# A change to a kernel

A Trainium2 kernel in raw Bass. Each change is traced through the code before it is run; then its result is given, and at the end why.

## The inputs

From the reference program:

~~~python
D_MODEL = 1024
BATCH = 1
SEQ = 512
DEPTH = 1
GRID_W = 64
CTX_LEN = 256
N_MIXERS = 4
N_MOD = 6
EPS = 1e-6
FFN_HIDDEN = -(-8 * D_MODEL // (3 * 256)) * 256
GLA_HEADS = 4
GLA_QK = D_MODEL // 2
GLA_VD = D_MODEL
GLA_DK = GLA_QK // GLA_HEADS
GLA_DV = GLA_VD // GLA_HEADS
GLA_RANK = 16
GLA_GATE_NORM = 16.0
GLA_CHUNK = 64
GLA_IN = 2 * GLA_QK + GLA_VD + D_MODEL + 2 * GLA_RANK
HY_SHORT = 3
HY_BANDS = 16
HY_EMB = 1 + 2 * HY_BANDS
HY_FILTER_DIM = 64
HY_DECAY_TARGET = 1e-2
HY_FAST_DECAY = 0.3
HY_SLOW_DECAY = 1.5
ML_HEADS = 4
ML_INNER = 2 * D_MODEL
ML_DH = ML_INNER // ML_HEADS
ML_BLOCK = 4
ML_NBLOCKS = ML_INNER // ML_BLOCK
ML_CONV = 3
ML_CHUNK = 64
S5_GROUP = 16
S5_GROUPS = D_MODEL // S5_GROUP
S5_STATE = 64
S5_DT_MIN = 1e-3
S5_DT_MAX = 1e-1
N_GLA = (DEPTH + 3) // N_MIXERS
N_HY = (DEPTH + 2) // N_MIXERS
N_ML = (DEPTH + 1) // N_MIXERS
N_S5 = DEPTH // N_MIXERS
MIX_WIDTH = D_MODEL
POOL_WIDTH = MIX_WIDTH // 2
POOL_WINDOWS = (2, 4, 8, 16)
RET_HEADS = 4
def setup_inputs(seed=0):
    out = dict(first_inputs(seed))
    for name, value in second_inputs(seed + 1).items():
        if name != "x":
            out[name + "_2"] = value
    return out
def setup_inputs(seed=0):
    import zlib
    import numpy as np
    out = dict(_drawn_inputs(seed))
    spreads = {}
    factors = {'gla_norm_g': 5.065,
     'ffn1_norm_2': 3.046,
     'pool_scale_2': 2.761,
     'ret_norm_2': 4.333,
     'ffn2_norm_2': 3.824}
    for name, (base, spread) in spreads.items():
        noise = np.random.default_rng([zlib.crc32(name.encode()), seed]).standard_normal(out[name].shape)
        drawn = base * np.exp(spread * noise) if base else spread * noise
        out[name] = jnp.asarray(drawn.astype(out[name].dtype))
    for name, factor in factors.items():
        out[name] = (out[name] * factor).astype(out[name].dtype)
    return out
~~~

## The kernel

This version passes the check below. Parts that the changes do not touch are left out, as marked.

~~~python
from contextlib import ExitStack, contextmanager
import numpy as np
import concourse.bass as bass
from concourse import mybir
ALU = mybir.AluOpType
ACT = mybir.ActivationFunctionType
F32 = mybir.dt.float32
F32R = mybir.dt.float32r
U32 = mybir.dt.uint32
P = 128
D = 1024
T = 512
TC = 256
KD = D // P
F = 2816
KF = F // P
UC = 256
CPU = UC // P
# ... lines 19 to 24 left out
NCH = T // CHUNK
# ... lines 26 to 33 left out
for _name, _w in (("c", 2 * KD), ("mod_b", 6 * KD), ("norm_g", 4 * KD), ("b_gate", 2 * HG), ("gla_g", 2),
                  ("ffn1_g", KD), ("mix_g", KD), ("pool_scale", 4), ("ret_g", 4), ("ffn2_g", KD),
                  ("final_g", KD)):
    COLS[_name] = _n
    _n += _w
NCOLS = _n
GATE_ORDER = [d * HG + h for h in range(HG) for d in range(2)]
class Counts:
    def __init__(self, eng):
        self.eng, self.n, self.i, self.per = eng, {}, None, {}
    def expect(self, sem, more=1):
        self.n[sem] = self.n.get(sem, 0) + more
    def has(self, sem):
        return self.n.get(sem, 0) > 0
    def now(self, sem, back=0):
        value = self.n.get(sem, 0) - back
        assert value > 0, str(sem)
        if self.i is not None and self.per.get(sem, 0):
            value = self.i * self.per[sem] + value
        return value
    def next(self, sem, more=1):
        self.expect(sem, more)
        return self.now(sem)
    def upto(self, sem, value):
        self.n[sem] = max(value, self.n.get(sem, 0))
        return self.now(sem)
# ... lines 60 to 66 left out
        for sem, n in self.n.items():
# ... lines 68 to 71 left out
def build(nc, a):
    with ExitStack() as ctx:
        sems = {}
        def sem(name):
            if name not in sems:
                sems[name] = ctx.enter_context(nc.semaphore(name))
            return sems[name]
        top = [256]
        def place(name, shape, dtype=F32, at=None):
            size = int(np.prod(shape[1:])) * 4
            if at is None:
                at = top[0]
                top[0] += (size + 31) // 32 * 32
            assert at + size <= nc.sbuf_usable_end, (name, at, size)
            return nc.alloc_sbuf_tensor_at(name, shape, dtype, offset=at)
        def here(size):
            at = top[0]
            top[0] += size
            return at
        KB = 1024
        base = nc.sbuf_base
        top[0] = (base + 31) // 32 * 32
        w_raw = [place(f"w_raw{s}", [P, KD, UC]) for s in range(2)]
        w_hi = [place(f"w_hi{s}", [P, KD, UC], F32R) for s in range(2)]
        w_lo = [place(f"w_lo{s}", [P, KD, UC], F32R) for s in range(2)]
        mod_raw = place("mod_raw", [P, KD, P])
        xT = place("xT", [P, KD, T])
        act_at = here(32 * KB)
        a_hi = place("a_hi", [P, KD, T], F32R, act_at)
        a_lo = place("a_lo", [P, KD, T], F32R, act_at + 16 * KB)
        y_ffn = place("y_ffn", [P, KD, T], F32, act_at)
# ... lines 103 to 108 stand in the diff
        vc = [place(f"vc{s}", [P, 2, DV], F32, big + (12 + 2 * s) * KB) for s in range(2)]
        qT = place("qT", [P, HG, T], F32, big + 16 * KB)
        v = place("v", [P, PAIRS, D], F32, big + 24 * KB)
# ... lines 112 to 125 left out
        sr = place("sr", [P, KD, T], F32, big + 64 * KB)
# ... lines 127 to 143 left out
        tmp = [place(f"tmp{s}", [P, T]) for s in range(4)]
        col4 = place("col4", [P, 16])
        root4 = place("root4", [P, 16])
# ... lines 147 to 152 stand in the diff
        mod = place("mod", [P, 6 * KD, 2])
        gain = place("gain", [P, 5, KD])
        end16 = place("end16", [P, HG])
        sc = place("sc", [P, KD, 2])
        ident = place("ident", [P, P])
        ones = place("ones", [P, P])
        masks = place("masks", [P, 2, P])
        reset = place("reset", [P, T])
        one = place("one", [P, 1])
        bank = [ctx.enter_context(nc.psum_tensor(f"bank{b}", [P, T], F32)) for b in range(8)]
        ready = [sem(f"bank_ready{b}") for b in range(8)]
        free = [sem(f"bank_free{b}") for b in range(8)]
        raw_loaded = [sem(f"raw_loaded{s}") for s in range(2)]
# ... lines 166 to 171 stand in the diff
        mix_loaded, stored = sem("mix_constants_loaded"), sem("out_stored")
        const_set, silu_c_done, mods_done = sem("constants_set"), sem("silu_c_done"), sem("modulation_done")
        sq_streamed, sq_stream_used = sem("square_streamed"), sem("square_stream_used")
        var_done, root_done, diag_done = sem("mean_square_done"), sem("inverse_root_done"), sem("diagonal_done")
        y_squared, sum_step = sem("y_squared"), sem("square_sum_step")
        y_scaled, x_added = sem("y_scaled"), sem("x_added")
        scaled, norm_hi, norm_lo = sem("norm_scaled"), sem("norm_hi_done"), sem("norm_lo_done")
        silu_done, prod_done, gate_hi, gated = sem("silu_done"), sem("product_done"), sem("gated_hi_done"), sem("gated_done")
        chunk_done, sq_done = sem("chunk_done"), sem("chunk_squared")
        pair_done = [sem(f"column_pair_done{j}") for j in range(2)]
        rank_hi, rank_lo, glr_hi = sem("rank_hi_done"), sem("rank_lo_done"), sem("glr_hi_done")
        act_step, dve_step = sem("act_step"), sem("dve_step")
# ... lines 184 to 194 left out
        sums_ready, roots_ready = sem("square_sums_ready"), sem("roots_spread")
# ... lines 196 to 204 left out
        half_summed, out_done = sem("half_pair_summed"), sem("out_chunk_done")
        def col(name, j=0, n=1):
            return cols[:, COLS[name] + j:COLS[name] + j + n]
        def flat(t):
            return t[:].rearrange("p a b -> p (a b)")
# ... lines 210 to 217 left out
        def _(sp):
            cnt = Counts(sp)
            sp.dma_start(cols[:], a["cols"]).then_inc(cols_loaded, 16)
            sp.dma_start(xT[:], a["x_fm"]).then_inc(x_loaded, 16)
            sp.dma_start(cT[:], a["ctx_fm"]).then_inc(c_loaded, 16)
            sp.dma_start(ident[:], a["ident"]).then_inc(consts_loaded, 16)
            def load(s, src, width=UNIT):
                sp.wait_ge(hi_done[s], cnt.next(hi_done[s]))
                sp.wait_ge(lo_done[s], cnt.next(lo_done[s]))
                sp.dma_start(flat(w_raw[s])[:, 0:width], src).then_inc(raw_loaded[s], 16)
            def load_tile(j):
# ... lines 229 to 245 stand in the diff
                    m = n + 2
                    load(m % 2, a["gla_in"][m] if m < 12 else a["gla_out"][m - 12])
# ... lines 248 to 250 left out
            def ffn(w_in, w_out):
                both = {x[s]: 1 for x in (hi_done, lo_done) for s in range(2)}
                with cnt.loop(F // UC, both) as i:
                    for s in range(2):
                        load(s, w_in[bass.ds(i * 2 + s, 1)].rearrange("u p w -> p (u w)"))
                with cnt.loop(D // UC, {x: 2 for x in both}) as i:
                    for j, (k0, k1) in enumerate(OUT_PARTS):
                        src = w_out[bass.ds(i, 1), :, k0 * UC:k1 * UC].rearrange("u p w -> p (u w)")
                        load(j % 2, src, (k1 - k0) * UC)
            ffn(a["ffn0_in"], a["ffn0_out"])
            ffn(a["ffn1_in"], a["ffn1_out"])
            for n in range(10):
                load(n % 2, a["mix_in"][n])
                if n == 1:
                    sp.wait_ge(chunk_done, 2 * KD)
                    for dst, name in ((trig, "trig"), (decay, "decay"), (pool_w, "pool_w"), (pool_n, "pool_n")):
                        sp.dma_start(dst[:], a[name]).then_inc(mix_loaded, 16)
# ... lines 268 to 270 left out
            for m in range(KD):
                sp.wait_ge(out_done, m + 1)
                sp.dma_start(a["out"][:, m], y_ffn[:, m]).then_inc(stored, 16)
            sp.wait_ge(stored, 16 * KD)
# ... lines 275 to 284 left out
        def _(pe):
            cnt = Counts(pe)
            filled = [False] * 8
            def take(b):
                if filled[b]:
                    pe.wait_ge(free[b], cnt.next(free[b]))
                filled[b] = True
            def mm(out, lhs, rhs, first, last):
                return pe.matmul(out, lhs, rhs, start=first, stop=last, skip_group_check=True)
            def mm3(out, lhs, rhs, first, last):
                mm(out, lhs[0], rhs[0], first, False)
                mm(out, lhs[0], rhs[1], False, False)
# ... lines 297 to 303 stand in the diff
                order = [(k, c) for k in range(KD) for c in range(CPU)] if by_chunk else \
                        [(k, c) for c in range(CPU) for k in range(KD)]
                for k, c in order:
                    if by_chunk is norm_lo and c == 0:
                        pe.wait_ge(norm_lo, cnt.next(norm_lo))
                    if by_chunk is mixed_lo and c == 0 and k >= KD - HR:
                        pe.wait_ge(mixed_lo, cnt.upto(mixed_lo, k + 1))
# ... lines 311 to 316 stand in the diff
                return m
            def broadcast(b, n, diag):
                pe.wait_ge(diag_done, cnt.next(diag_done))
                mm(bank[b][:, 0:n], ones[:], diag[:, 0:n], True, True).then_inc(roots_ready, 1)
            def stats_streamed(b, n):
                for m in range(KD):
                    pe.wait_ge(sq_streamed, cnt.next(sq_streamed))
# ... lines 324 to 336 stand in the diff
            broadcast(6, T, tmp[3])
# ... lines 338 to 350 stand in the diff
                    pe.wait_ge(norm_lo, cnt.next(norm_lo))
                    m = mm3(bank[b][:, 0:n], (wr_hi[:, k], wr_lo[:, k]), (parts[0][:, k], parts[1][:, k]), k == 0, k == KD - 1)
                m.then_inc(glr_ready, 1)
# ... lines 354 to 360 stand in the diff
                        for k in range(KD):
# ... lines 362 to 368 stand in the diff
            pe.wait_ge(free[4], cnt.next(free[4]))
            filled[3] = filled[4] = False
            gla_unit(1, (3, 4), 5)
            pe.wait_ge(rank_lo, 3)
            def gates(i):
                g = GATE_ORDER[i]
                for part, c0, n in ((0, 0, T), (1, T, TC)):
                    x = 3 + 2 * part + i % 2
                    take(x)
                    filled[x] = False
# ... lines 379 to 382 left out
                    mm(bank[x][:, 0:n], wg[:, g * P:(g + 1) * P], glr[:, c0:c0 + n], True, True).then_inc(gates_ready, 1)
# ... lines 384 to 389 left out
            def context_keys(h):
                pe.wait_ge(ctx_key, cnt.next(ctx_key))
                pe.wait_ge(log_gate, cnt.upto(log_gate, 2 * (2 * h + 3) if h < 2 else 16))
                for j in range(4):
                    m = pe.transpose(bank[5][:, j * P:(j + 1) * P], dec_k[0][0][:, j * P:(j + 1) * P], ident[:])
                m.then_inc(ctx_keys_ready, 1)
            def v_unit(h):
                s = h % 2
                context_keys(h)
                if h < 2:
                    gates(4 + 2 * h)
# ... lines 401 to 406 stand in the diff
                            m = mm3(bank[b][:, j * DV:(j + 1) * DV],
# ... lines 408 to 414 stand in the diff
                filled[2] = False
                pe.wait_ge(log_gate, cnt.upto(log_gate, 12 if h == 0 else 16))
                take(6)
                for d in range(2):
                    for t in range(2):
                        m = mm(bank[6][:, d * DV:(d + 1) * DV], dec_k[0][1][:, (2 * d + t) * P:(2 * d + t + 1) * P],
                               vc[h % 2][:, t], t == 0, t == 1)
                m.then_inc(ctx_state_ready, 1)
# ... lines 423 to 430 stand in the diff
            def scores(n):
                qd, kd, ke = dec_k[n % 2]
# ... lines 433 to 439 left out
                for t in range(PAIRS):
                    m = mm(bank[4][:, t * P:(t + 1) * P], kd[:, t * P:(t + 1) * P], qd[:, t * P:(t + 1) * P], True, True)
                m.then_inc(scan_scores, 1)
            def scan(n):
                h, d, g = head_of(n)
                order = range(NCH) if d == 0 else range(NCH)[::-1]
# ... lines 446 to 492 left out
                scan(n)
            pe.wait_ge(o_summed, cnt.next(o_summed, HG))
            for h in range(HG):
                m = token_sums(4, PAIRS * h, tmp[h], T, True, True)
            m.then_inc(sums_ready, 1)
# ... lines 498 to 505 stand in the diff
                stats_streamed(5, T)
                broadcast(5, T, tmp[3])
            pe.wait_ge(sum_step, cnt.next(sum_step, KD))
            for b in range(4):
                take(b)
                filled[b] = False
            double_norm()
            def ffn(final=False):
                def group(by_chunk=None):
                    if cnt.has(silu_done):
                        pe.wait_ge(silu_done, cnt.now(silu_done))
                    unit(0, (0, 1), (a_hi, a_lo), by_chunk, silu_in)
                    cnt.expect(silu_done, CPU)
                    if cnt.has(gated):
                        pe.wait_ge(gated, cnt.now(gated))
                    unit(1, (2, 3), (a_hi, a_lo), None, up_ready)
                    cnt.expect(gated, CPU)
                    filled[0] = filled[1] = filled[2] = filled[3] = False
                def out_body():
                    for j in range(2):
                        pe.wait_ge(pair_done[j], cnt.now(pair_done[j]))
# ... lines 527 to 532 stand in the diff
                                    m = mm3(bank[b][:], weights(s, k - k0, c), (g_hi[:, k], g_lo[:, k]), k == 0, k == KF - 1)
                                if k1 == KF:
                                    m.then_inc(out_ready, 1)
                            if k1 < KF:
                                m.then_inc(unit_used[s], 1)
                        cnt.expect(pair_done[j])
# ... lines 539 to 545 stand in the diff
                    out_body()
                    out_body()
                else:
                    with cnt.loop(2, {lo_done[0]: 4, lo_done[1]: 4, pair_done[0]: 1, pair_done[1]: 1}):
                        out_body()
                pe.wait_ge(pair_done[1], cnt.now(pair_done[1]))
# ... lines 552 to 555 left out
            for n in range(6):
                banks = ((0, 1), (2, 3))[n % 2]
# ... lines 558 to 577 left out
            for g in range(4):
# ... lines 579 to 581 left out
                mm(bank[6][:], pool_w[:, g], pool_u[g][:], True, True).then_inc(pool_mapped, 1)
# ... lines 583 to 642 left out
            for n in range(4):
                for b in range(4):
                    filled[b] = False
                if n >= 2:
                    pe.wait_ge(pair_done[n % 2], cnt.upto(pair_done[n % 2], base[n % 2] + 1))
                unit(n % 2, ((0, 1), (2, 3))[n % 2], (m_hi, m_lo), mixed_lo if n == 0 else None, mix_out)
            for j in range(2):
                pe.wait_ge(pair_done[j], cnt.upto(pair_done[j], base[j] + 2))
# ... lines 651 to 656 left out
        def _(act):
            cnt = Counts(act)
            def split_hi(s):
                act.wait_ge(raw_loaded[s], cnt.next(raw_loaded[s], 16))
                nc.scalar.activation(flat(w_hi[s]), flat(w_raw[s]), ACT.Copy).then_inc(hi_done[s], 1)
            def stream_squares(src, n, summed=False):
                for m in range(KD):
# ... lines 664 to 667 left out
                    nc.scalar.activation(tmp[m % 2][:, 0:n], src[:, m], ACT.Square).then_inc(sq_streamed, 1)
                cnt.expect(sq_stream_used)
            def norm_his(dst, n, shift=None):
                for m in range(KD):
                    act.wait_ge(scaled, cnt.next(scaled))
                    if shift is None:
                        ins = nc.scalar.activation(dst[:, m], tmp[m % 2][:, 0:n], ACT.Copy)
                    else:
                        ins = nc.scalar.activation(dst[:, m], tmp[m % 2][:, 0:n], ACT.Identity, bias=shift(m))
# ... lines 677 to 685 left out
            act.wait_ge(cols_loaded, 16)
            nc.scalar.activation(flat(sc), col("c", 0, 2 * KD), ACT.Silu).then_inc(silu_c_done, 1)
# ... lines 688 to 695 stand in the diff
            norm_his(hc_hi, TC, lambda m: mod[:, m, 1:2])
            split_hi(1)
# ... lines 698 to 700 left out
            def gate_logs(i):
                g = GATE_ORDER[i]
                parts = [(part, tmp[2 * part + i % 2][:, 0:n]) for part, n in ((0, T), (1, TC))]
# ... lines 704 to 710 left out
                for part, t in parts:
                    act.wait_ge(abs_done, cnt.now(abs_done, 1 - part))
                    nc.scalar.activation(t, t, ACT.Exp, scale=-1.0).then_inc(act_step, 1)
                    cnt.expect(act_step)
                for part, t in parts:
                    act.wait_ge(act_step, cnt.now(act_step, 1 - part))
# ... lines 717 to 735 left out
            for h in range(HG):
# ... lines 737 to 745 left out
                nc.scalar.activation(dec_k[0][1][:], bank[5][:], ACT.Copy).then_inc(ctx_tok, 1)
# ... lines 747 to 792 left out
            for m in range(KD):
                act.wait_ge(scaled, cnt.next(scaled))
                nc.scalar.activation(a_hi[:, m], sr[:, m], ACT.Copy).then_inc(norm_hi, 1)
            for n in range(4):
                for c in range(CPU):
# ... lines 798 to 800 left out
                    if m >= 2:
                        act.wait_ge(sum_step, cnt.next(sum_step))
                    nc.scalar.activation(tmp[m % 2][:], bank[b][:], ACT.Square).then_inc(y_squared, 1)
# ... lines 804 to 810 left out
            def ffn(final=False):
                def group():
                    split_hi(1)
                    if cnt.has(gated):
                        act.wait_ge(gated, cnt.now(gated))
                    for c in range(CPU):
                        act.wait_ge(silu_in, cnt.next(silu_in))
                        nc.scalar.activation(tmp[c][:], bank[c][:], ACT.Silu).then_inc(silu_done, 1)
# ... lines 819 to 821 left out
                def out_body(final=False):
                    for j in range(2):
                        split_hi(1)
                        act.wait_ge(unit_used[0], cnt.next(unit_used[0]))
                        split_hi(0)
                        act.wait_ge(unit_used[1], cnt.next(unit_used[1]))
                        split_hi(1)
                        if not (final and j == 1):
                            act.wait_ge(unit_used[0], cnt.next(unit_used[0]))
# ... lines 831 to 833 left out
                with cnt.loop(F // UC - 1, {raw_loaded[0]: 16, raw_loaded[1]: 16, gated: CPU,
# ... lines 835 to 838 left out
                    out_body(True)
                else:
# ... lines 841 to 848 stand in the diff
            ffn()
            norm_his(a_hi, T)
# ... lines 851 to 858 left out
            for n in range(2):
                for b in (2 * n, 2 * n + 1):
                    t = 2 * (b % 2)
                    act.wait_ge(ready[b], cnt.next(ready[b]))
                    nc.scalar.activation(vr[:, t:t + 2, n * UC:(n + 1) * UC],
# ... lines 864 to 880 left out
            def mixed_upper(h):
                act.wait_ge(scaled, cnt.next(scaled))
# ... lines 883 to 901 left out
        def _(dve):
            cnt = Counts(dve)
            V = nc.vector
            def split_lo(s):
                dve.wait_ge(hi_done[s], cnt.next(hi_done[s]))
                V.tensor_tensor(flat(w_lo[s]), flat(w_raw[s]), flat(w_hi[s]).bitcast(F32), ALU.subtract).then_inc(lo_done[s], 1)
            def mean_square(b, n, width):
                dve.wait_ge(sums_ready, cnt.next(sums_ready))
                V.tensor_scalar(col4[:, 0:n], bank[b][:, 0:n], 1.0 / width, EPS, ALU.mult, ALU.add).then_inc(var_done, 1)
            def diagonal(dst, n, c0=0):
                V.tensor_tensor(dst[:, 0:n * P].rearrange("p (t q) -> p t q", q=P), spread(ident[:], 1, [P, n, P]),
                                spread(root4[:, c0:c0 + n], 2, [P, n, P]), ALU.mult).then_inc(diag_done, 1)
# ... lines 914 to 918 left out
            def norm_parts(src, b, gains, n, hi, lo, shift=None):
                def lower(m):
# ... lines 921 to 923 left out
                    if shift is None:
                        V.tensor_tensor(lo[:, m], t, up, ALU.subtract).then_inc(norm_lo, 1)
                        cnt.expect(norm_lo)
                    else:
                        V.scalar_tensor_tensor(lo[:, m], t, shift(m), up, ALU.add, ALU.subtract).then_inc(norm_lo, 1)
                        cnt.expect(norm_lo)
                for m in range(KD):
                    if m >= 2:
                        dve.wait_ge(norm_lo, cnt.now(norm_lo))
                    V.scalar_tensor_tensor(tmp[m % 2][:, 0:n], src[:, m], gains(m), bank[b][:, 0:n], ALU.mult, ALU.mult).then_inc(scaled, 1)
# ... lines 934 to 940 left out
            dve.wait_ge(consts_loaded, 16)
            mean_square(6, PAIRS, D)
            dve.wait_ge(root_done, cnt.next(root_done))
            diagonal(tmp[3], PAIRS)
            mean_square(5, 2, D)
            dve.wait_ge(root_done, cnt.next(root_done))
            diagonal(dec_k[0][2], 2)
            dve.wait_ge(roots_ready, cnt.next(roots_ready, 2))
            dve.wait_ge(rank_hi, cnt.next(rank_hi))
            V.tensor_tensor(flat(wr_lo), small_raw[:, 0], flat(wr_hi).bitcast(F32), ALU.subtract).then_inc(rank_lo, 1)
            dve.wait_ge(rank_hi, cnt.next(rank_hi))
# ... lines 952 to 959 stand in the diff
            for u in range(2):
                V.scalar_tensor_tensor(gain[:, u], mod[:, KD:2 * KD, u], 1.0, col("norm_g", 0, KD), ALU.add, ALU.mult).then_inc(mods_done, 1)
                cnt.expect(mods_done)
            dve.wait_ge(mods_done, cnt.now(mods_done))
            norm_parts(xT, 6, lambda m: gain[:, 0, m:m + 1], T, a_hi, a_lo, lambda m: mod[:, m, 0:1])
            dve.wait_ge(norm_lo, cnt.now(norm_lo))
# ... lines 966 to 975 left out
            V.tensor_copy(kcT[:, 0:2].rearrange("p a b -> p (a b)"), bank[2][:]).then_inc(free[2], 1)
            split_lo(0)
# ... lines 978 to 984 stand in the diff
                for dst, part, n in parts:
                    dve.wait_ge(abs_done, cnt.next(abs_done))
                    V.tensor_scalar(dst[:, g], bank[3 + 2 * part + i % 2][:, 0:n], col("b_gate", g), 0.0, ALU.add, ALU.min).then_inc(log_min, 1)
                    cnt.expect(log_min)
                for dst, part, n in parts:
                    dve.wait_ge(ln_done, cnt.next(ln_done))
                    dve.wait_ge(log_min, cnt.now(log_min, 1 - part))
                    V.tensor_tensor(dst[:, g], dst[:, g], tmp[2 * part + i % 2][:, 0:n], ALU.subtract).then_inc(log_gate, 1)
                    cnt.expect(log_gate)
                for dst, part, n in parts:
                    dve.wait_ge(log_gate, cnt.now(log_gate, 1 - part))
                    x = dst[:, g, ::-1] if part == 0 and g >= HG else dst[:, g]
                    keep = reset[:] if part == 0 else one[:, 0:1].to_broadcast([P, n])
                    V.tensor_tensor_scan(x, keep, x, 0.0, ALU.mult, ALU.add).then_inc(scanned, 1)
                    cnt.expect(scanned)
                if g < HG:
                    dve.wait_ge(scanned, cnt.now(scanned))
                    V.tensor_scalar(end16[:, g:g + 1], Gc[:, g, TC - 1:TC], 1.0 / GATE_NORM, None, ALU.mult).then_inc(ctx_end, 1)
# ... lines 1003 to 1008 left out
            for h in range(HG):
                dve.wait_ge(ctx_exp, cnt.next(ctx_exp, 2))
                V.memset(dec_k[0][0][:, TC:TC + 1], 1.0).then_inc(dve_step, 1)
                dve.wait_ge(dve_step, cnt.next(dve_step))
                e = dec_k[0][0][:].rearrange("p (d t) -> p d t", d=2)
                V.tensor_tensor(e, e, spread(kcT[:, h], 1, [P, 2, TC]), ALU.mult).then_inc(ctx_key, 1)
# ... lines 1015 to 1018 left out
                V.tensor_copy(flat(vc[h % 2]), bank[2][:]).then_inc(free[2], 1)
# ... lines 1020 to 1028 left out
            def decayed(n, j):
# ... lines 1030 to 1032 left out
                if j == 0:
                    V.tensor_tensor(ke[:], ke[:], kT[:, h], ALU.mult).then_inc(dec_done, 1)
                elif j == 1:
                    V.scalar_tensor_tensor(qd[:], qd[:], DK ** -0.5, qT[:, h], ALU.mult, ALU.mult).then_inc(dec_done, 1)
# ... lines 1037 to 1046 left out
            for d in range(2):
                V.memset(flat(st[d]), 0.0).then_inc(dve_step, 1)
                dve.wait_ge(dve_step, cnt.next(dve_step))
# ... lines 1050 to 1055 left out
            dve.wait_ge(mod_used, cnt.next(mod_used, 3 * KD))
            V.tensor_tensor(mod[:, 2 * KD:5 * KD, 0], bank[7][:, 0:3 * KD], col("mod_b", 2 * KD, 3 * KD), ALU.add).then_inc(free[7], 1)
            cnt.expect(free[7])
            dve.wait_ge(free[7], cnt.now(free[7]))
            V.tensor_tensor(gain[:, 2], mod[:, 2 * KD:3 * KD, 0], col("norm_g", KD, KD), ALU.mult)
            V.scalar_tensor_tensor(gain[:, 3], mod[:, 4 * KD:5 * KD, 0], 1.0, col("norm_g", 2 * KD, KD), ALU.add, ALU.mult).then_inc(dve_step, 1)
            dve.wait_ge(dve_step, cnt.next(dve_step))
            dve.wait_ge(silu_r, cnt.next(silu_r))
            def scan(n):
                h, d, g = head_of(n)
                order = range(NCH) if d == 0 else range(NCH)[::-1]
# ... lines 1067 to 1069 left out
                for j in range(NCH - 1):
                    w = 7 * n + j
                    dve.wait_ge(kv_ready, cnt.next(kv_ready))
                    if j:
                        dve.wait_ge(state_done, cnt.now(state_done))
# ... lines 1075 to 1079 left out
                    V.scalar_tensor_tensor(state[w % 4][:], prev, ends[n % 2][:, c:c + 1], bank[6 + j % 2][:, 0:DV],
                                           ALU.mult, ALU.add).then_inc(state_done, 1)
# ... lines 1082 to 1093 left out
            for h in range(HG):
                diagonal(tmp[h], PAIRS, PAIRS * h)
            def lower_o(m):
                dve.wait_ge(norm_hi, cnt.next(norm_hi))
                V.tensor_tensor(a_lo[:, m], sr[:, m], a_hi[:, m].bitcast(F32), ALU.subtract).then_inc(norm_lo, 1)
                cnt.expect(norm_lo)
            for m in range(KD):
                if m % 2 == 0:
                    dve.wait_ge(roots_ready, cnt.next(roots_ready))
                V.tensor_tensor(sr[:, m], sr[:, m], bank[4 + m // 2][:], ALU.mult).then_inc(scaled, 1)
                cnt.expect(scaled)
# ... lines 1105 to 1118 stand in the diff
            dve.wait_ge(mod_used, cnt.next(mod_used, KD))
            V.tensor_tensor(mod[:, 5 * KD:, 0], bank[7][:, 3 * KD:4 * KD], col("mod_b", 5 * KD, KD), ALU.add).then_inc(dve_step, 1)
            dve.wait_ge(dve_step, cnt.next(dve_step))
            V.tensor_tensor(gain[:, 4], mod[:, 5 * KD:, 0], col("norm_g", 3 * KD, KD), ALU.mult).then_inc(dve_step, 1)
            dve.wait_ge(dve_step, cnt.next(dve_step))
            def double_norm(y, c, gains, shift=None):
                stats(6, tmp[3])
                for m in range(KD + 1):
                    if m < KD:
                        V.scalar_tensor_tensor(y[:, m], y[:, m], gain[:, c, m:m + 1], bank[6][:], ALU.mult, ALU.mult).then_inc(y_scaled, 1)
                        cnt.expect(y_scaled)
                    if m:
                        dve.wait_ge(y_scaled, cnt.now(y_scaled, 1 if m < KD else 0))
                        V.tensor_tensor(xT[:, m - 1], xT[:, m - 1], y[:, m - 1], ALU.add).then_inc(x_added, 1)
                stats(5, tmp[3])
                norm_parts(xT, 5, gains, T, a_hi, a_lo, shift)
            def sum_pair(banks, chunks, half, to_x, j):
                dst = xT if to_x else y_ffn
                for c in range(CPU):
# ... lines 1138 to 1141 left out
                    at = dst[:, chunks[c]]
                    if len(at.shape) == 3:
                        at = at.rearrange("p o t -> p (o t)")
                    b = bank[banks[c]][:]
                    if not to_x:
                        ins = V.tensor_scalar(at, b, 1.0, None, ALU.mult)
                    else:
                        ins = V.scalar_tensor_tensor(at, b, 0.5 if half else 1.0, at, ALU.mult, ALU.add)
                    ins.then_inc(chunk_done, 1)
                    cnt.expect(chunk_done)
                dve.wait_ge(pair_done[1 - j], cnt.now(pair_done[1 - j]))
                for c in range(CPU):
                    at = dst[:, chunks[c]]
                    if len(at.shape) == 3:
                        at = at.rearrange("p o t -> p (o t)")
                    dve.wait_ge(chunk_done, cnt.now(chunk_done, 1 - c))
                    V.tensor_tensor(tmp[c][:], at, at, ALU.mult).then_inc(sq_done, 1)
                    cnt.expect(sq_done)
                for c in range(CPU):
# ... lines 1161 to 1167 stand in the diff
                    split_lo(1)
                    split_lo(0)
                    for c in range(CPU):
                        dve.wait_ge(silu_done, cnt.next(silu_done))
                        dve.wait_ge(up_ready, cnt.next(up_ready))
                        if cnt.has(gated):
                            dve.wait_ge(gated, cnt.now(gated, 1 - c))
                        V.tensor_tensor(tmp[2 + c][:], tmp[c][:], bank[2 + c][:], ALU.mult).then_inc(prod_done, 1)
                        cnt.expect(prod_done)
                        V.tensor_tensor(hidden(g_hi, m0, c), tmp[c][:], bank[2 + c][:], ALU.mult).then_inc(gate_hi, 1)
                        cnt.expect(gate_hi)
                    for c in range(CPU):
                        dve.wait_ge(prod_done, cnt.now(prod_done, 1 - c))
                        dve.wait_ge(gate_hi, cnt.now(gate_hi, 1 - c))
                        V.tensor_tensor(hidden(g_lo, m0, c), tmp[2 + c][:], hidden(g_hi, m0, c).bitcast(F32), ALU.subtract).then_inc(gated, 1)
                        cnt.expect(gated)
# ... lines 1184 to 1190 left out
                        chunks = [bass.ds(i * 4 + (2 * j + c), 1) if not isinstance(i, int) else 4 * i + 2 * j + c for c in range(CPU)]
                        sum_pair((4 + 2 * j, 5 + 2 * j), chunks, True, to_x, j)
                def hidden(t, m0, c):
# ... lines 1194 to 1207 stand in the diff
                else:
                    with cnt.loop(2, {hi_done[0]: 4, hi_done[1]: 4, out_ready: 2 * CPU, chunk_done: 2 * CPU,
                                      sq_done: 2 * CPU, half_summed: 2, pair_done[0]: 1, pair_done[1]: 1}) as i:
# ... lines 1211 to 1215 left out
            stats(6, tmp[3])
            norm_parts(xT, 6, lambda m: col("mix_g", m), T, a_hi, a_lo)
            split_lo(1)
            dve.wait_ge(mix_loaded, 64)
            def pooling(g):
# ... lines 1221 to 1224 left out
                while s < w:
                    nxt = tmp[2 + turn]
                    V.tensor_copy(nxt[:, 0:s], cur[:, 0:s])
                    V.tensor_tensor(nxt[:, s:T], cur[:, s:T], cur[:, 0:T - s], ALU.add).then_inc(dve_step, 1)
                    dve.wait_ge(dve_step, cnt.next(dve_step))
                    cur, s, turn = nxt, 2 * s, 1 - turn
                V.tensor_tensor(cur[:, 0:16], cur[:, 0:16], pool_n[:, g], ALU.mult).then_inc(dve_step, 1)
                dve.wait_ge(dve_step, cnt.next(dve_step))
                V.scalar_tensor_tensor(u[:], cur[:], 1.0 / w, u[:], ALU.mult, ALU.subtract).then_inc(pooled, 1)
                cnt.expect(pooled)
                dve.wait_ge(pooled, cnt.now(pooled))
            def rotate(n):
                dst = kr if n < 4 else qr
                for c in range(CPU):
# ... lines 1239 to 1242 left out
                    if cnt.has(roped):
                        dve.wait_ge(roped, cnt.now(roped, 1 if c == 0 else 0))
                    V.tensor_tensor(t[0:64, :], b[64:128, :], trig[64:128, 1], ALU.mult)
                    V.tensor_tensor(t[64:128, :], b[0:64, :], trig[0:64, 1], ALU.mult)
                    V.tensor_tensor(dst[:, h], b[:], trig[:, 0], ALU.mult).then_inc(dve_step, 1)
                    dve.wait_ge(dve_step, cnt.next(dve_step))
                    V.tensor_tensor(dst[:, h], dst[:, h], t[:], ALU.add).then_inc(roped, 1)
# ... lines 1250 to 1270 left out
            def ret_decayed_scores(h):
                dve.wait_ge(ret_scored, cnt.next(ret_scored))
                V.tensor_tensor(ret_p[h % 2][:].rearrange("p (t q) -> p t q", q=P), bank[4][:].rearrange("p (t q) -> p t q", q=P),
                                spread(decay[:, 2, h], 1, [P, RCH, P]), ALU.mult).then_inc(ret_scores, 1)
            def ret_state(h):
# ... lines 1276 to 1278 left out
                V.tensor_scalar(r[:, 0], bank[7][:, 0:P], 1.0, None, ALU.mult).then_inc(r_state, 1)
                cnt.expect(r_state)
                for t in (1, 2):
                    dve.wait_ge(r_state, cnt.now(r_state))
                    V.scalar_tensor_tensor(r[:, t], r[:, t - 1], whole, bank[7][:, t * P:(t + 1) * P], ALU.mult, ALU.add).then_inc(r_state, 1)
                    cnt.expect(r_state)
            def ret_gated(h):
# ... lines 1286 to 1289 left out
                V.scalar_tensor_tensor(gr[:, h], bank[h % 2][:], col("ret_g", h), gr[:, h], ALU.mult, ALU.mult).then_inc(ret_o, 1)
                cnt.expect(ret_o)
            def ret_norm(h):
# ... lines 1293 to 1296 left out
                dve.wait_ge(ret_o, cnt.now(ret_o))
                V.tensor_tensor(gr[:, h], gr[:, h], bank[6][:], ALU.mult).then_inc(scaled, 1)
# ... lines 1299 to 1301 left out
            for g in range(4):
                dve.wait_ge(mixed_hi, cnt.next(mixed_hi))
                V.scalar_tensor_tensor(m_lo[:, g], bank[6][:], col("pool_scale", g), m_hi[:, g].bitcast(F32),
                                       ALU.mult, ALU.subtract).then_inc(mixed_lo, 1)
# ... lines 1306 to 1318 left out
            for h in range(1, HR):
# ... lines 1320 to 1322 left out
                ret_norm(h - 1)
                ret_gated(h)
# ... lines 1325 to 1331 stand in the diff
                if n < 3:
                    split_lo(n % 2)
            stats(6, tmp[3])
            norm_parts(xT, 6, lambda m: col("ffn2_g", m), T, a_hi, a_lo)
            ffn(True, final=True)
            stats(6, tmp[3])
            for m in range(KD):
                V.scalar_tensor_tensor(y_ffn[:, m], xT[:, m], col("final_g", m), bank[6][:], ALU.mult, ALU.mult).then_inc(out_done, 1)
def _units(w):
    n = w.shape[1] // UC
    return w.reshape(KD, P, n, UC).transpose(2, 1, 0, 3).reshape(n, P, UNIT)
# ... lines 1343 to 1351 left out
def _constants():
# ... lines 1353 to 1355 left out
    masks = np.stack([same & (j <= i), same & (j >= i)], 1).astype(f)
    reset = np.ones((P, T), f)
# ... lines 1358 to 1403 left out
        "mod01": _units(mod[:, :2 * D]), "mod25": _tiles(mod[:, 2 * D:]),
# ... lines 1405 to 1427 left out
~~~

## The check

Each version is built for the chip and then run in the instruction-level simulator with its race detector on. The run must end, and the outputs must be finite and agree with the reference within bounds. A version can fail by a data race, a semaphore race, a deadlock, NaN or inf, wrong values, a read of memory that it has not written, or a refusal by the build. The simulator fills memory that was never written with NaN and refuses most reads of bytes that still belong to an earlier tile.

## Change 1, to the kernel above

~~~diff
--- before.py
+++ after.py
@@ -103,6 +103,8 @@
         big = here(88 * KB)
         g_hi = place("g_hi", [P, KF, T], F32R, big)
         g_lo = place("g_lo", [P, KF, T], F32R, big + 44 * KB)
+        mod_w = [place(f"mod_w{n}", [P, KD, UC], F32, at) for n, at in
+                 enumerate([act_at + 8 * KB * n for n in range(4)] + [big + n * KB for n in (8, 16, 40, 56)])]
         kT = place("kT", [P, HG, T], F32, big)
         cT = place("cT", [P, KD, TC], F32, big)
         kcT = place("kcT", [P, HG, TC], F32, big + 8 * KB)
@@ -147,6 +149,7 @@
         power = place("power", [P, 16])
         dec_k = [[place(f"{x}0", [P, T]) for x in ("qd", "kd", "ke")],
                  [place(f"{x}1", [P, T], F32, big + (8 + 2 * j) * KB) for j, x in enumerate(("qd", "kd", "ke"))]]
+        sq_sum = dec_k[0][0]
         ret_q, ret_k, ret_p = ([tmp[j], dec_k[0][i]] for i, j in enumerate((0, 1, 3)))
         ends = [place(f"ends{s}", [P, NCH]) for s in range(2)]
         cols = place("cols", [P, NCOLS])
@@ -166,6 +169,9 @@
         hi_done = [sem(f"weight_hi_done{s}") for s in range(2)]
         lo_done = [sem(f"weight_lo_done{s}") for s in range(2)]
         unit_used = [sem(f"unit_used{s}") for s in range(2)]
+        mod_w_loaded = [sem(f"mod_weights_loaded{n}") for n in range(8)]
+        masks_loaded = sem("masks_loaded")
+        mod_w_used = sem("mod_weights_used")
         mod_loaded, mod_used = sem("mod_tile_loaded"), sem("mod_tile_used")
         cols_loaded, x_loaded, c_loaded = sem("cols_loaded"), sem("x_loaded"), sem("context_loaded")
         rank_loaded, consts_loaded = sem("rank_weights_loaded"), sem("constants_loaded")
@@ -229,17 +235,14 @@
                 if j:
                     sp.wait_ge(mod_used, cnt.next(mod_used))
                 sp.dma_start(flat(mod_raw), a["mod25"][j]).then_inc(mod_loaded, 16)
-            for n in range(10):
-                s = n % 2
-                if n >= 2:
-                    sp.wait_ge(unit_used[s], cnt.next(unit_used[s]))
-                src = a["mod01"][n] if n < 8 else a["gla_in"][n - 8]
-                sp.dma_start(flat(w_raw[s]), src).then_inc(raw_loaded[s], 16)
+            for n in range(8):
+                sp.dma_start(flat(mod_w[n]), a["mod01"][n]).then_inc(mod_w_loaded[n], 16)
                 if n == 3:
                     sp.dma_start(small_raw[:], a["rank_w"]).then_inc(rank_loaded, 16)
-                if n == 5:
-                    sp.dma_start(masks[:], a["masks"]).then_inc(consts_loaded, 16)
-                    sp.dma_start(reset[:], a["reset"]).then_inc(consts_loaded, 16)
+            for n in range(2):
+                sp.dma_start(flat(w_raw[n]), a["gla_in"][n]).then_inc(raw_loaded[n], 16)
+            sp.dma_start(masks[:], a["masks"]).then_inc(masks_loaded, 16)
+            sp.dma_start(reset[:], a["reset"]).then_inc(masks_loaded, 16)
             load_tile(0)
             for n in range(16):
                 if n + 2 < 16:
@@ -297,7 +300,12 @@
                 return mm(out, lhs[1], rhs[0], False, last)
             def weights(s, k, c):
                 return w_hi[s][:, k, c * P:(c + 1) * P], w_lo[s][:, k, c * P:(c + 1) * P]
-            def unit(s, banks, acts, by_chunk=None, says=None):
+            def mod_tile(j):
+                pe.wait_ge(mod_loaded, cnt.next(mod_loaded, 16))
+                for k in range(KD):
+                    m = mm(bank[7][:, j:j + 1], mod_raw[:, k], sc[:, k, 0:1], k == 0, k == KD - 1)
+                m.then_inc(mod_used, 1)
+            def unit(s, banks, acts, by_chunk=None, says=None, tile=None):
                 pe.wait_ge(lo_done[s], cnt.next(lo_done[s]))
                 for b in banks:
                     take(b)
@@ -311,6 +319,8 @@
                     m = mm3(bank[banks[c]][:], weights(s, k, c), (acts[0][:, k], acts[1][:, k]), k == 0, k == KD - 1)
                     if k == KD - 1:
                         m.then_inc(says or ready[banks[c]], 1)
+                    if tile is not None and order.index((k, c)) == KD - 1:
+                        mod_tile(tile)
             def token_sums(b, col0, src, n, first, last):
                 for j in range(n // P):
                     m = mm(bank[b][:, col0 + j:col0 + j + 1], src[:, j * P:(j + 1) * P], ones[:, 0:1], first and j == 0, last)
@@ -324,13 +334,8 @@
                     ins = token_sums(b, 0, tmp[m % 2], n, m == 0, m == KD - 1)
                     ins.then_inc(sq_stream_used if m < KD - 1 else sums_ready, 1)
             def stats_summed(b):
-                token_sums(b, 0, tmp[2], T, True, True).then_inc(sums_ready, 1)
+                token_sums(b, 0, sq_sum, T, True, True).then_inc(sums_ready, 1)
                 broadcast(b, T, tmp[3])
-            def mod_tile(j):
-                pe.wait_ge(mod_loaded, cnt.next(mod_loaded, 16))
-                for k in range(KD):
-                    m = mm(bank[7][:, j:j + 1], mod_raw[:, k], sc[:, k, 0:1], k == 0, k == KD - 1)
-                m.then_inc(mod_used, 1)
             pe.wait_ge(const_set, 3)
             stats_streamed(6, T)
             stats_streamed(5, TC)
@@ -338,13 +343,12 @@
             broadcast(5, TC, dec_k[0][2])
             pe.wait_ge(silu_c_done, 1)
             for n in range(8):
-                s = n % 2
-                pe.wait_ge(raw_loaded[s], cnt.next(raw_loaded[s], 16))
+                pe.wait_ge(mod_w_loaded[n], 16)
                 for c in range(CPU):
                     j = CPU * n + c
                     for k in range(KD):
-                        m = mm(bank[7][:, 2 * j:2 * j + 2], w_raw[s][:, k, c * P:(c + 1) * P], sc[:, k], k == 0, k == KD - 1)
-                m.then_inc(unit_used[s], 1)
+                        m = mm(bank[7][:, 2 * j:2 * j + 2], mod_w[n][:, k, c * P:(c + 1) * P], sc[:, k], k == 0, k == KD - 1)
+            m.then_inc(mod_w_used, 1)
             pe.wait_ge(rank_lo, 1)
             for b, n, parts in ((3, T, (a_hi, a_lo)), (4, TC, (hc_hi, hc_lo))):
                 for k in range(KD):
@@ -354,7 +358,7 @@
             filled[3] = filled[4] = True
             def gla_unit(n, banks, cx):
                 s = n % 2
-                unit(s, banks, (a_hi, a_lo))
+                unit(s, banks, (a_hi, a_lo), tile=2 * n)
                 if cx is not None:
                     take(cx)
                     for c in range(CPU):
@@ -362,7 +366,6 @@
                             m = mm3(bank[cx][:, c * TC:(c + 1) * TC], weights(s, k, c), (hc_hi[:, k], hc_lo[:, k]),
                                     k == 0, k == KD - 1)
                     m.then_inc(ready[cx], 1)
-                mod_tile(2 * n)
                 mod_tile(2 * n + 1)
             gla_unit(0, (0, 1), 2)
             pe.wait_ge(free[3], cnt.next(free[3]))
@@ -401,6 +404,8 @@
                     gates(5 + 2 * h)
                 pe.wait_ge(lo_done[s], cnt.next(lo_done[s]))
                 for b, tiles, parts in ((0, (0, 1), (a_hi, a_lo)), (1, (2, 3), (a_hi, a_lo)), (2, (0, 1), (hc_hi, hc_lo))):
+                    if b == 1:
+                        mod_tile(8 + 2 * h)
                     take(b)
                     for j, t in enumerate(tiles):
                         for k in range(KD):
@@ -408,7 +413,6 @@
                                     (parts[0][:, k, t * P:(t + 1) * P], parts[1][:, k, t * P:(t + 1) * P]),
                                     (w_hi[s][:, k], w_lo[s][:, k]), k == 0, k == KD - 1)
                     m.then_inc(ready[b], 1)
-                mod_tile(8 + 2 * h)
                 mod_tile(9 + 2 * h)
                 pe.wait_ge(ctx_tok, cnt.upto(ctx_tok, h + 1))
                 take(2)
@@ -423,8 +427,7 @@
             for h in range(HG):
                 v_unit(h)
             for n in range(4):
-                unit(n % 2, ((0, 1), (3, 4))[n % 2], (a_hi, a_lo))
-                mod_tile(16 + 2 * n)
+                unit(n % 2, ((0, 1), (3, 4))[n % 2], (a_hi, a_lo), tile=16 + 2 * n)
                 mod_tile(17 + 2 * n)
             filled[7] = True
             filled[3] = filled[4] = False
@@ -498,8 +501,7 @@
             for h in range(HG):
                 broadcast(4 + h, T, tmp[h])
             for n in range(4):
-                unit(n % 2, ((0, 1), (2, 3))[n % 2], (a_hi, a_lo), norm_lo if n == 0 else None)
-                mod_tile(24 + 2 * n)
+                unit(n % 2, ((0, 1), (2, 3))[n % 2], (a_hi, a_lo), norm_lo if n == 0 else None, tile=24 + 2 * n)
                 mod_tile(25 + 2 * n)
             def double_norm():
                 stats_summed(6)
@@ -527,6 +529,8 @@
                         for q, (k0, k1) in enumerate(OUT_PARTS):
                             s = q % 2
                             pe.wait_ge(lo_done[s], cnt.next(lo_done[s]))
+                            if k1 == KF:
+                                pe.wait_ge(gated, cnt.now(gated))
                             for c in range(CPU):
                                 b = 4 + 2 * j + c
                                 for k in range(k0, k1):
@@ -539,7 +543,7 @@
                 group(norm_lo)
                 with cnt.loop(F // UC - 1, {lo_done[0]: 1, lo_done[1]: 1, silu_done: CPU, gated: CPU}):
                     group()
-                pe.wait_ge(gated, cnt.now(gated))
+                pe.wait_ge(gated, cnt.now(gated, CPU))
                 for j in range(2):
                     cnt.expect(pair_done[j])
                 if final:
@@ -688,8 +692,6 @@
             act.wait_ge(rank_loaded, 16)
             nc.scalar.activation(flat(wr_hi), small_raw[:, 0], ACT.Copy).then_inc(rank_hi, 1)
             nc.scalar.activation(wg_hi[:], small_raw[:, 1], ACT.Copy).then_inc(rank_hi, 1)
-            for s in range(2):
-                cnt.expect(raw_loaded[s], 4 * 16)
             act.wait_ge(mods_done, cnt.next(mods_done))
             norm_his(a_hi, T, lambda m: mod[:, m, 0:1])
             split_hi(0)
@@ -841,8 +843,6 @@
                     with cnt.loop(2, {raw_loaded[0]: 64, raw_loaded[1]: 64, unit_used[0]: 4, unit_used[1]: 2,
                                       out_ready: 2 * CPU}):
                         out_body()
-            cnt.expect(unit_used[0], 4)
-            cnt.expect(unit_used[1], 4)
             double_norm_act(lambda m: mod[:, 3 * KD + m, 0:1])
             ffn()
             double_norm_act(None)
@@ -952,8 +952,7 @@
             V.tensor_copy(wg[0:64, :], wg_hi[0:64, :].bitcast(F32)).then_inc(rank_lo, 1)
             V.tensor_tensor(wg[64:128, :], small_raw[64:128, 1], wg_hi[64:128, :].bitcast(F32), ALU.subtract).then_inc(rank_lo, 1)
             dve.wait_ge(cols_loaded, 16)
-            dve.wait_ge(unit_used[0], cnt.next(unit_used[0], 4))
-            dve.wait_ge(unit_used[1], cnt.next(unit_used[1], 4))
+            dve.wait_ge(mod_w_used, 1)
             V.tensor_tensor(mod[:, 0:2 * KD], bank[7][:, 0:4 * KD].rearrange("p (j v) -> p j v", v=2),
                             spread(col("mod_b", 0, 2 * KD), 2, [P, 2 * KD, 2]), ALU.add).then_inc(dve_step, 1)
             dve.wait_ge(dve_step, cnt.next(dve_step))
@@ -978,7 +977,7 @@
             dve.wait_ge(ready[5], cnt.next(ready[5]))
             V.tensor_copy(kcT[:, 2:4].rearrange("p a b -> p (a b)"), bank[5][:]).then_inc(free[5], 1)
             split_lo(1)
-            dve.wait_ge(consts_loaded, 48)
+            dve.wait_ge(masks_loaded, 32)
             def log_gates(i):
                 g = GATE_ORDER[i]
                 parts = ((G, 0, T), (Gc, 1, TC))
@@ -1105,14 +1104,14 @@
                 if m:
                     lower_o(m - 1)
             lower_o(KD - 1)
-            V.memset(tmp[2][:], 0.0).then_inc(dve_step, 1)
+            V.memset(sq_sum[:], 0.0).then_inc(dve_step, 1)
             dve.wait_ge(dve_step, cnt.next(dve_step))
             for n in range(4):
                 for c in range(CPU):
                     dve.wait_ge(y_squared, cnt.next(y_squared))
                     if cnt.has(sum_step):
                         dve.wait_ge(sum_step, cnt.now(sum_step))
-                    V.tensor_tensor(tmp[2][:], tmp[2][:], tmp[c][:], ALU.add).then_inc(sum_step, 1)
+                    V.tensor_tensor(sq_sum[:], sq_sum[:], tmp[c][:], ALU.add).then_inc(sum_step, 1)
                     cnt.expect(sum_step)
                 if n < 3:
                     split_lo(n % 2)
@@ -1161,7 +1160,7 @@
                     dve.wait_ge(sq_done, cnt.now(sq_done, 1 - c))
                     if c:
                         dve.wait_ge(half_summed, cnt.now(half_summed))
-                    V.tensor_tensor(tmp[2][:], tmp[2][:], tmp[c][:], ALU.add).then_inc(pair_done[j] if c else half_summed, 1)
+                    V.tensor_tensor(sq_sum[:], sq_sum[:], tmp[c][:], ALU.add).then_inc(pair_done[j] if c else half_summed, 1)
                     cnt.expect(pair_done[j] if c else half_summed)
             def ffn(to_x, final=False):
                 def group(m0):
@@ -1194,14 +1193,14 @@
                     if isinstance(m0, int):
                         return t[:, m0 + c]
                     return t[:, bass.ds(m0 * CPU + (CPU + c), 1)].rearrange("p o t -> p (o t)")
+                for j in range(2):
+                    V.memset(sq_sum[:, j * (T // 2):(j + 1) * (T // 2)], 0.0).then_inc(pair_done[j], 1)
+                    cnt.expect(pair_done[j])
                 group(0)
                 with cnt.loop(F // UC - 1, {hi_done[0]: 1, hi_done[1]: 1, up_ready: CPU, silu_done: CPU,
                                             prod_done: CPU, gate_hi: CPU, gated: CPU}) as i:
                     group(i)
                 dve.wait_ge(gated, cnt.now(gated))
-                for j in range(2):
-                    V.memset(tmp[2][:, j * (T // 2):(j + 1) * (T // 2)], 0.0).then_inc(pair_done[j], 1)
-                    cnt.expect(pair_done[j])
                 if final:
                     out_body(0)
                     out_body(1, True)
@@ -1325,7 +1324,7 @@
                 if h + 1 < HR:
                     ret_state(h + 1)
             ret_norm(HR - 1)
-            V.memset(tmp[2][:], 0.0).then_inc(dve_step, 1)
+            V.memset(sq_sum[:], 0.0).then_inc(dve_step, 1)
             dve.wait_ge(dve_step, cnt.next(dve_step))
             for n in range(4):
                 sum_pair((2 * (n % 2), 2 * (n % 2) + 1), (CPU * n, CPU * n + 1), False, True, n % 2)
~~~

### Trace

1. The diff, hunk by hunk.
- `mod_w`: eight 8 KB F32 tiles over `act_at` (32 KB) and `big` + 8, 16, 40, 56 KB.
- `sq_sum = dec_k[0][0]` replaces `tmp[2]` as the square accumulator.
- New semaphores `mod_w_loaded[0..7]`, `masks_loaded`, `mod_w_used`.
- SP: eight `mod01` loads with no waits; `w_raw[0..1]` get `gla_in[0..1]` at once; masks and reset count on `masks_loaded`.
- PE: `mod_tile` is defined earlier; `unit` gains `tile` and runs `mod_tile(tile)` (bank 7) after `order` index KD-1 = 7.
- PE: `stats_summed` reads `sq_sum`; the mod loop reads `mod_w[n]`, with one `mod_w_used` at the end.
- `gla_unit`, `v_unit` (before b == 1), the 16+2n units and the 24+2n units move their even tile earlier.
- `ffn` on PE: a wait `now(gated, CPU)` before the output phase, and the full `gated` wait before the last part.
- ACT drops `expect(raw_loaded, 64)` and `expect(unit_used, 4)`.
- DVE waits `mod_w_used` 1 and `masks_loaded` 32; memsets and adds use `sq_sum`; the ffn memset moves before `group(0)`.

2. `mod_w` memory. Is anything live there at load time? `a_hi`/`a_lo` are first written by ACT and DVE after `mods_done`, which follows DVE's `dve.wait_ge(mod_w_used, 1)`, posted by the last mod matmul. The Trainium skill's TensorE page says matmuls start and complete in program order, so that one increment covers all eight tiles. `cT` at `big` + 0..8 KB does not meet `big` + 8. `kcT` (8..16) and `qT` (16..24) are filled from later matmul results. The placements on lines 112 to 125 are left out, so 40..48 and 56..64 cannot be checked in full. Each tile has its own load semaphore with a wait for 16, so no partial count is met.

3. Semaphore counts. Previously `raw_loaded[s]` reached 64 from the mod units and ACT expected that; now the `gla_in` loads are the first 16 and ACT's first `next(raw_loaded[s], 16)` is 16. `unit_used` had 4 increments each from the mod loop; these are gone, and so are ACT's `expect(…, 4)` and DVE's two waits. The base is 0 on both sides. `masks_loaded` gets 16 + 16 and is awaited at 32; `consts_loaded` now has only the ident load, awaited at 16. These agree.

4. Could SP and PE deadlock with the earlier tile? For n = 0, `load_tile(0)` is issued before the loop. For tile 2n the loading code on lines 248 to 250 is left out, but it can only need earlier `mod_used` counts, and `load(n+1)` before it needs the splits of unit n-1, which PE already needed to run that unit. Tile 2 in unit 1 needs `mod_used` 2, posted by `mod_tile(1)` at the end of unit 0. Nothing printed makes a cycle.

5. `sq_sum`. Does an earlier use of `dec_k[0][0]` survive? Its scan use as `qd` is read by PE before `o_summed`; the memset follows the scan on DVE and the head roots that PE sums after it. In ffn the memset moves ahead of `group(0)`; the last reader is `stats_summed`, whose `sums_ready` DVE has awaited in `stats`. The reason for the move is that `tmp[2]` serves `prod_done` in the gate groups, and `sq_sum` does not. The memsets' `pair_done` increments stay in number, two per ffn.

6. `gated`. PE now enters the output phase with the last group's `gated` pending. The parts with k1 < KF read chunks below the last group's 20 and 21 if the split is at multiples of 8 or smaller (OUT_PARTS is left out), and the part with k1 == KF waits for the full count. No printed line contradicts it.

7. Mid-unit tiles in the column order. With `by_chunk` None, order index 7 is (k=7, c=0), so `mod_tile` runs between two finished accumulation groups, in bank 7, while the units use other banks. The `start` flag on a bank 7 column clears bits only over bank 7, where earlier columns are complete; the data stays, as the Trainium skill's PSUM page states. Is bank 7 being read then? For tiles 0..23 DVE's copy of `bank[7][:, 0:4 * KD]` precedes `mods_done`, hence the normalised operands of unit 0; the later copy waits `mod_used` 24. Closed for these.

8. The unit with tile 24 is different: `unit(n % 2, …, norm_lo if n == 0 else None, tile=24 + 2 * n)`. For n = 0 `by_chunk` is `norm_lo`, so order is (0,0), (0,1), (1,0), … and index 7 is (k=3, c=1). PE waits `norm_lo` once per k at c == 0. The 16 increments of the two earlier norms are consumed in the rank loop, so by index 7 it has waited 17, 18, 19, 20: chunks 0 to 3 only.

9. What else lives in bank 7 then? Just before these units PE runs `for h in range(HG): broadcast(4 + h, T, tmp[h])`, so h = 3 fills all 512 columns of bank 7 with head 3's roots. DVE consumes them: `V.tensor_tensor(sr[:, m], sr[:, m], bank[4 + m // 2][:], ALU.mult)`; m = 6 and 7 read the whole of bank 7.

10. DVE's loop by hand: trip 0 scales chunk 0; trip m scales chunk m and then runs `lower_o(m - 1)`, posting `norm_lo`. `lower_o(3)`, the 20th increment, comes in trip 4 after scaling chunk 4. Trips 5, 6, 7 are still ahead. PE, having seen 20, goes on through (3,1) to `mod_tile(24)`, which waits only for `mod_loaded` and writes `bank[7][:, 24:25]`.

11. Is there any other order? `mod_loaded` for tile 24 needs `mod_used` 24, posted before the scan; the load can finish long before. DVE's wait at m = 6 is on `roots_ready` from `broadcast(7)`, which precedes the unit on PE and says nothing of the later tile. `mod_tile` has no `take(7)`. So the write to column 24 and the two DVE reads of columns 0..511 are unordered, in one bank and all quadrants. In the old position `mod_tile(24)` followed the whole unit, hence `norm_lo` 24, after both reads. The PSUM page warns that TensorE writes against VectorE reads in one bank and quadrant collide; a write landing first would also replace head 3's root for token 24.

12. Weighing: steps 2 and 6 leave only unseen lines; step 11 is a missing order on every schedule, visible to a race detector before any output comparison. Wrong values are a possible consequence only. The forecast is a data race on bank 7 between `mod_tile(24)` and the scaling of chunks 6 and 7.

Verdict before the run: it fails with a data race (chance of passing: 4 in 100).

### Result

The version failed with a data race.

~~~text
PsumBankConflict: PSUM bank conflict (core 0): DVE READ(bank7) and the earlier PE WRITE(bank7) both use PSUM bank 7, partitions 0-31, and nothing orders them: the earlier instruction is PE instruction #1879 and engine DVE is only synchronized with PE instructions through #1854.
Prior Instruction I-2705 :  PE Matmult wait:S[mod_tile_loaded]>=400 out=[dt.float32@bank7_set+24:[[512, 128], [1, 1]]] in=[dt.float32@sc_150_set:[[16, 128], [1, 1]], dt.float32@mod_raw_55_set:[[1024, 128], [1, 128]]] start_tensor_calc=True stop_tensor_calc=False tile_size=(128, 128) tile_position=(0, 0) 
Current Instruction I-7378 : DVE TensorTensor wait:S[roots_spread]>=6 out=[dt.float32@sr_109_set+3072:[[4096, 128], [1, 512]]] in=[dt.float32@sr_109_set+3072:[[4096, 128], [1, 512]], dt.float32@bank7_set:[[512, 128], [1, 512]]] op=AluOpType.mult  update:S[norm_scaled]++1
~~~

## Trying a fix

Steps 8 to 11 found this fault. The PE write waits on `mod_tile_loaded` 400, so it is tile 24, at `bank7_set+24`. The DVE read, `sr` offset 3072, is the scaling of chunk 6. The repair must hold the tile until `norm_lo` 24, which PE awaits at (KD - 1, 0).

~~~diff
--- before.py
+++ after.py
@@ -320,5 +320,5 @@
                     if k == KD - 1:
                         m.then_inc(says or ready[banks[c]], 1)
-                    if tile is not None and order.index((k, c)) == KD - 1:
+                    if tile is not None and (k, c) == (KD - 1, 0):
                         mod_tile(tile)
             def token_sums(b, col0, src, n, first, last):
~~~

In column order (KD - 1, 0) is still index 7, so only tile 24 moves, to index 14, still inside its unit. There PE has seen the last `lower_o`, which through `norm_hi` and `scaled` follows both reads of bank 7. No count or space changes. The remaining risk is a hidden fault in what ran later: `sq_sum` in the retention part, or the early output phase, where `OUT_PARTS` is left out. Both look ordered, so a pass is likely. Chance of passing: 86 in 100.

The patched version passed the check.

The pass confirms that tile 24 was the fault; the patched version was not run on a chip. The patch cures it: PE now waits for both reads of bank 7, and the tile stays inside its unit, only later. The "must" in the try is too strong: `norm_lo` 23, from `lower_o(6)`, already comes after the scaling of chunk 7 in DVE's in-order queue. The early output phase rested partly on the left-out `OUT_PARTS`, and the order of `sq_sum` in the retention part, where `ret_q[1]` is the same memory, rested on left-out lines.

## Why change 1 failed

The deciding rule, from the Trainium skill's PSUM page and the message, is that two engines on one bank and quadrant need an order. In the kernel before the change the tile followed the whole unit, whose waits came after both reads. A chip could be harmed, depending on timing: overlap raises `PSUM_COLLISION` with wrong reads, and an early write replaces head 3's root for token 24 (not run).

The trace in hindsight. The forecast was right, by the real cause, and the deciding steps 8 to 11 hold. The message does not name chunk 7, but the same missing order covers it.

One detail of step 2 is false: `kcT` holds 4 × 256 × 4 bytes, so it spans 8..12 KB of `big`, not 8..16; `vc` takes 12..16, and `dec_k[1]` also lies in that range. These too are written only later, so the conclusion of the step stands. In step 7 "between two finished accumulation groups" is inexact: at index 7 the group of c = 0 is finished and that of c = 1 has not begun, so no group of the unit is open and the step's conclusion stands.

Steps 2, 4 and 6 rested partly on left-out lines: the placements in `big`, the loading lines and `OUT_PARTS`. The pass of the patched version, which keeps those parts, settles these doubts for the check, though not for a chip.

To carry over. When a matmul is moved into the middle of a unit that waits chunk by chunk, recount the semaphore value reached at that point and check whether another engine may still read or write the matmul's PSUM bank in a quadrant that the matmul writes, since any column there conflicts.
